# A change to a kernel

A Trainium2 kernel in raw Bass for eight cores. Each change is traced through the code before it is run; then its result is given, and at the end why.

## The inputs

From the reference program:

~~~python
D_MODEL = 1024
BATCH = 8
SEQ = 2048
DEPTH = 1
DEC_BATCH = 128
DEC_SEQ = 8
PAST_LEN = 16384
MIX_W = D_MODEL
LRU_W = MIX_W // 2
LRU_HEADS = 8
LRU_HD = LRU_W // LRU_HEADS
LRU_C = 8.0
CONV_W = 4
POOL_W = MIX_W - LRU_W
POOL_WINDOWS = (2, 4, 8, 16)
POOL_GROUPS = len(POOL_WINDOWS)
POOL_GW = POOL_W // POOL_GROUPS
POOL_BUF = max(POOL_WINDOWS) - 1
D_FF = ((8 * D_MODEL // 3 + 127) // 128) * 128
FFN_CONV_W = 3
EPS = 1e-6
def setup_inputs(seed: int = 0) -> dict:
    key = jax.random.key(seed)
    ks = iter(jax.random.split(key, 40))
    f32 = jnp.float32
    def nrm(shape, s):
        return jax.random.normal(next(ks), shape, f32) * s
    L = DEPTH
    a0 = jax.random.uniform(next(ks), (L, LRU_W), f32, 0.9, 0.999)
    s = a0 ** (1.0 / LRU_C)
    lam = jnp.log(s) - jnp.log1p(-s)
    return {
        "x_prompt": nrm((BATCH, SEQ, D_MODEL), 1.0),
        "x_sample": nrm((DEC_BATCH, DEC_SEQ, D_MODEL), 1.0),
        "c_prompt": nrm((BATCH, D_MODEL), 1.0),
        "c_sample": nrm((DEC_BATCH, D_MODEL), 1.0),
        "state_conv": nrm((L, DEC_BATCH, CONV_W - 1, LRU_W), 1.0),
        "state_lru": nrm((L, DEC_BATCH, LRU_W), 0.5),
        "state_pool": nrm((L, DEC_BATCH, POOL_BUF, POOL_W), 1.0),
        "state_ffn_conv": nrm((L, DEC_BATCH, FFN_CONV_W - 1, 2 * D_FF), 1.0),
        "w_ada": nrm((L, D_MODEL, 6 * D_MODEL), D_MODEL ** -0.5),
        "b_ada": nrm((L, 6 * D_MODEL), 0.01),
        "g_pre1": 1.0 + nrm((L, D_MODEL), 0.1),
        "w_in": nrm((L, D_MODEL, 2 * LRU_W + POOL_W), D_MODEL ** -0.5),
        "w_conv": nrm((L, CONV_W, LRU_W), CONV_W ** -0.5),
        "b_conv": nrm((L, LRU_W), 0.01),
        "w_a": nrm((L, LRU_HEADS, LRU_HD, LRU_HD), LRU_HD ** -0.5),
        "b_a": nrm((L, LRU_W), 0.01),
        "w_i": nrm((L, LRU_HEADS, LRU_HD, LRU_HD), LRU_HD ** -0.5),
        "b_i": nrm((L, LRU_W), 0.01),
        "lam": lam,
        "w_pool": nrm((L, POOL_GROUPS, POOL_GW, POOL_GW), POOL_GW ** -0.5),
        "pool_scale": 1.0 + nrm((L, POOL_W), 0.1),
        "w_out": nrm((L, LRU_W + POOL_W, D_MODEL), (LRU_W + POOL_W) ** -0.5),
        "g_post1": 1.0 + nrm((L, D_MODEL), 0.1),
        "g_pre2": 1.0 + nrm((L, D_MODEL), 0.1),
        "w_up": nrm((L, D_MODEL, 2 * D_FF), D_MODEL ** -0.5),
        "w_fconv": nrm((L, FFN_CONV_W, 2 * D_FF), FFN_CONV_W ** -0.5),
        "b_fconv": nrm((L, 2 * D_FF), 0.01),
        "w_down": nrm((L, D_FF, D_MODEL), D_FF ** -0.5),
        "g_post2": 1.0 + nrm((L, D_MODEL), 0.1),
    }
~~~

## The kernel

This version passes the check below. Parts that the changes do not touch are left out, as marked.

~~~python
import numpy as np
from contextlib import ExitStack
import concourse.bass as bass
import concourse.mybir as mybir
from concourse.bass_utils import run_bass_kernel_spmd
F32 = mybir.dt.float32
BF16 = mybir.dt.bfloat16
AF = mybir.ActivationFunctionType
ALU = mybir.AluOpType
NCORES = 8
D = 1024
SEQ = 2048
DFF = 2816
NJ = 22
TM = 512
NPT = SEQ // TM
NT = NPT + 1
NS = 17
# ... lines 19 to 21 left out
HS = 2 + SEQ
HB = HS + 160
HC = HB + 17
NU = NJ * NT
EPS = 1e-6
# ... lines 27 to 29 left out
SC, SL, SP_, PC, PL, PP, NSM = 0, 192, 256, 1216, 1228, 1232, 1292
# ... lines 31 to 41 left out
class Step:
    def __init__(self, sem):
        self.sem = sem
        self.n = 0
    def inc(self, ins):
        ins.then_inc(self.sem, 1)
        self.n += 1
        return self.n
# ... lines 50 to 57 left out
def build_nc():
    nc = bass.Bass("TRN2", target_bir_lowering=False)
    def din(name, shape, dt=F32):
        return nc.dram_tensor(name, list(shape), dt, kind="ExternalInput").ap()
    def dout(name, shape, dt=F32):
        return nc.dram_tensor(name, list(shape), dt, kind="ExternalOutput").ap()
# ... lines 64 to 79 left out
    yp = dout("yp", [SEQ, D])
    ys = dout("ys", [128, D])
# ... lines 82 to 85 left out
    with ExitStack() as st:
        def at(name, off, shape, dt=F32):
            return nc.alloc_sbuf_tensor_at("sb_" + name, list(shape), dt, offset=BASE + off)
        def sem(name):
            return st.enter_context(nc.semaphore(name))
# ... lines 91 to 99 left out
        w_in_sb = at("w_in_sb", 43584, [128, 12, 8, 128], BF16)
# ... lines 101 to 103 left out
        SC1 = at("SC1", 87616, [128, 1024])
        SC2 = at("SC2", 91712, [128, 1024])
        G1 = at("G1", 95808, [128, 1024])
        hb = at("hb", 99904, [128, 4, 1024], BF16)
# ... lines 108 to 111 left out
        bF = at("bF", 136768, [128, 12, 17])
# ... lines 113 to 121 left out
        xr = at("xr", 188256, [128, 2, 1024])
        xn = at("xn", 196448, [128, 2, 1024])
        rt = at("rt", 204640, [128, 2, 1024])
        stage = at("stage", 7936, [128, 2, 8, 1024], BF16)
        bada = at("bada", 40960, [12, 512])
        silu = at("silu", 2080, [128, 8, 17], BF16)
        sel = at("sel", 2368, [12, 12, 17])
        onerow = at("onerow", 3200, [17, 128])
# ... lines 130 to 135 stand in the diff
        acc = at("acc", 157248, [128, 3, 2, 512])
        stF = at("stF", 169536, [128, 2, NJ, 17, 2])
        NWA = 18
        wdA = at("wdA", 175520, [128, NWA, 1024], BF16)
        wdB = at("wdB", 149056, [128, NJ - NWA, 1024], BF16)
        G2 = at("G2", 16384, [128, 2, 1024])
        x1l = at("x1l", 24576, [128, 4, 1024])
        rt2 = at("rt2", 157248, [128, 2, 1024])
        ps = st.enter_context(nc.psum_tensor("ps", [128, 8, 512], F32))
        d_vecs, d_cst, d_bada, d_sel, d_stm, d_stf = [sem("d_" + n) for n in ("vecs", "cst", "bada", "sel", "stm", "stf")]
        d_gb = [sem("d_gb%d" % i) for i in range(2)]
        d_ada = [sem("d_ada%d" % i) for i in range(2)]
        d_win = [sem("d_win%d" % i) for i in range(2)]
        d_wg, d_wpool, d_wout = sem("d_wg"), sem("d_wpool"), sem("d_wout")
        d_xn = [sem("d_xn%d" % i) for i in range(2)]
        d_x0 = [sem("d_x0%d" % i) for i in range(2)]
        d_xr = [sem("d_xr%d" % i) for i in range(2)]
        d_x1 = [sem("d_x1%d" % i) for i in range(2)]
        d_ms = [sem("d_ms%d" % i) for i in range(2)]
        d_mS1, d_mG, d_mS2 = sem("d_mS1"), sem("d_mG"), sem("d_mS2")
        d_wu = [sem("d_wu%d" % i) for i in range(4)]
# ... lines 157 to 162 stand in the diff
            sem("a_" + n) for n in ("ch", "silu", "bc", "be", "dv", "id", "P", "xc", "gg", "th", "a", "em", "rW", "r2", "r1", "T", "Z", "acc", "gelu", "rF")]
        v_ch, v_init, v_oh, v_dv, v_ada, v_bin, v_sb, v_n1, v_xc, v_pz, v_bt, v_hr, v_mix, v_rw, v_x1, v_n2, v_hw, v_hs, v_c, v_FS, v_F = [
            sem("v_" + n) for n in ("ch", "init", "oh", "dv", "ada", "bin", "sb", "n1", "xc", "pz", "bt", "hr", "mix", "rw", "x1", "n2", "hw", "hs", "c", "FS", "F")]
        g_hc, g_hp, g_tc, g_tp, g_xcb, g_a2, g_hs, g_ms, g_f = [
            sem("g_" + n) for n in ("hc", "hp", "tc", "tp", "xcb", "a2", "hs", "ms", "f")]
        def v_conv(q, k):
            return vecs[:, V_CONV + q * 6 + k: V_CONV + q * 6 + k + 1]
        def v_ffn(h, j, k):
            o = V_FFN + (h * NJ + j) * 4 + k
# ... lines 172 to 176 left out
        def stat(base, i, n=1):
            return stats[:, base + i:base + i + n]
        S_N1, S_W, S_N2, S_F = 0, 17, 34, 51
# ... lines 180 to 195 left out
        def bank2(lo):
            return ps[:, lo:lo + 2, :].rearrange("p a b -> p (a b)")
        def x_rows(k, i):
            if k == 0 and i >= 2:
                return x0b[:, i - 2, :], d_x0[i - 2], 16
            return xn[:, i % 2, :], d_xn[i % 2], 16 * (2 * k + i // 2 if k else 1)
        def turn_bank(n):
            return ps[:, n % 2, :].bitcast(BF16)
        def w_bank(k, i):
            return 6 if k == NPT else (0, 6, 2, 4)[i]
        PARTS = (1, 0, 2, 4, 3, 5)
# ... lines 207 to 215 stand in the diff
            j, r = divmod(n, NT)
            return (j, r) if j == 0 else (j, NPT if r == 0 else r - 1)
        def mixed(j):
            return NPT if j == 0 else NT * j
# ... lines 220 to 223 left out
        def u_ps(n, h, shift):
            b = ps[:, 2 * (n % 4) + h, :]
# ... lines 226 to 233 left out
        def u_pair(n):
            r = 2 * (n % 4)
            return ps[:, r:r + 2, 0:170].rearrange("p h (s w) -> p h s w", w=10)
        def u_of(i):
            return NT * (NJ - 1) + 1 + min(NPT - 1, ((i + 1) * 128 - 1) // STEP)
        def d_bank(i):
            return 2 * ((NU + i) % 4)
        def pe_prog(pe):
            need = Need(pe)
            def ada(pi):
                lo = ada_bank(pi)
# ... lines 245 to 254 stand in the diff
                    need(v_ada, 5)
                if pi in (1, 4):
                    for c in range(8):
                        for k in range(8):
                            ins = pe.matmul(ps[:, lo, c * 17:(c + 1) * 17], lhsT=stage[:, pi % 2, k, c * 128:(c + 1) * 128], rhs=silu[:, k, :],
                                            start=(k == 0), stop=(k == 7))
                    ins.then_inc(p_ada, 1)
                    return
                need(d_bada, 16)
                need(d_sel, 16)
                for half in range(2):
                    pe.matmul(ps[0:17, lo + half, :], lhsT=sel[:, 2 * PARTS[pi] + half, :], rhs=bada[:, :], start=True, stop=False)
                    for k in range(8):
                        ins = pe.matmul(ps[0:17, lo + half, :], lhsT=silu[:, k, :], rhs=stage[:, pi % 2, k, half * 512:(half + 1) * 512],
                                        start=False, stop=(k == 7))
                ins.then_inc(p_ada, 1)
# ... lines 271 to 286 stand in the diff
            def P(k, g):
                N = seqs(k)[0]
                need(d_win[1], 16)
                need(a_gg, 4 * k + 3 + g // 2)
                for kk in range(8):
                    ins = pe.matmul(ps[:, 2 + g, 0:N], lhsT=w_in_sb[:, 8 + g, kk, :], rhs=hT[:, kk, 0:N], start=(kk == 0), stop=(kk == 7))
                ins.then_inc(p_P, 1)
            def Q(k, q):
                N = seqs(k)[0]
                need(d_win[0], 16)
# ... lines 297 to 303 stand in the diff
                    need(a_gg, 4 * k + q - 1)
                for half, sg in ((0, p_X), (1, p_B)):
                    for kk in range(8):
                        ins = pe.matmul(ps[:, 2 + 2 * (q % 2) + half, 0:N], lhsT=w_in_sb[:, 4 * half + q, kk, :], rhs=hT[:, kk, 0:N],
                                        start=(kk == 0), stop=(kk == 7))
                    ins.then_inc(sg, 1)
            def gates(k, q):
# ... lines 311 to 319 stand in the diff
                ins.then_inc(p_Gt, 1)
            def Z(k, g):
# ... lines 322 to 329 stand in the diff
                need(a_Z, 4 * k + g - 1)
                pe.matmul(ps[:, 6 + g % 2, 0:N], lhsT=wpool_sb[:, g, :], rhs=pzin[:, g, 0:N], start=True, stop=True).then_inc(p_Z, 1)
            def W(k, i):
                lo = w_bank(k, i)
                need(d_wout, 16)
                need(a_Z, 4 * k + 4)
                need(v_mix, 4 * k + 4)
                if lo == 0:
                    need(a_T, last_turn(k))
                    need(v_ada, 6)
                elif lo == 6:
                    need(a_th, 4 * min(k + 1, NT - 1) + 4)
                else:
                    need(a_P, 4 * min(k + 1, NT - 1) + 4)
                for half in range(2):
                    for kk in range(8):
                        ins = pe.matmul(ps[:, lo + half, :], lhsT=mixT[:, kk, i * 128:(i + 1) * 128], rhs=w_out_sb[:, kk, half * 512:(half + 1) * 512],
                                        start=(kk == 0), stop=(kk == 7))
                ins.then_inc(p_W, 1)
            def T(key):
                kind, k, i = key
                n = TURN[key]
                need(a_id, 1)
                if kind == 1:
                    pe.wait_ge(v_n1, sub(k, i) + 1)
# ... lines 355 to 369 stand in the diff
                for c in range(8):
                    ins = pe.transpose(out=tb[:, c * 128:(c + 1) * 128], in_=hb[:, slot, c * 128:(c + 1) * 128], identity=identb[:])
                ins.then_inc(p_T, 1)
            def shift_up():
                need(d_wu[0], 16)
                need(g_ms, 1)
                need(v_rw, sub(NPT - 1, 3) + 1)
                need(a_P, 4 * NT)
                for h in range(2):
                    for kk in range(8):
                        ins = pe.matmul(ps[:, 4 + h, 0:17], lhsT=wu[:, 0, kk, h, :], rhs=h2T[:, kk, HB:HC], start=(kk == 0), stop=(kk == 7))
                ins.then_inc(p_be, 1)
            def U(n):
# ... lines 383 to 386 left out
                need(a_T, TURN[2, i, 3] if i < NPT else len(TURN))
                if n == 0:
                    need(a_T, TURN[2, NPT - 1, 3])
                if n == 1:
                    need(v_rw, sub(NPT - 1, 3) + 1)
                    need(a_P, 4 * NT)
                if n == 2:
                    need(a_be, 3)
                if n == 3:
                    need(v_rw, NS)
                for h in range(2):
# ... lines 398 to 400 left out
                    for kk in range(8):
                        ins = pe.matmul(ps[:, 2 * (n % 4) + h, 0:N], lhsT=wu[:, j % 4, kk, h, :], rhs=h2T[:, kk, c0:c0 + N], start=(kk == 0), stop=(kk == 7))
                    ins.then_inc(p_U, 1)
            def Dn(i):
                r = d_bank(i)
                need(d_wdA, 16)
                need(g_f, u_of(i) + 1)
# ... lines 408 to 413 stand in the diff
                    wd = wdA[:, j, :] if j < NWA else wdB[:, j - NWA, :]
                    for half in range(2):
                        ins = pe.matmul(ps[:, r + half, :], lhsT=fT[:, j, i * 128:(i + 1) * 128], rhs=wd[:, half * 512:(half + 1) * 512],
                                        start=(j == 0), stop=(j == NJ - 1))
# ... lines 418 to 434 stand in the diff
                    gates(k, 2)
                    P(k, 0)
                    P(k, 1)
                    gates(k, 3)
                    P(k, 2)
# ... lines 440 to 448 stand in the diff
                    if has(k - 1, i):
                        W(k - 1, i)
                if k < NT:
# ... lines 452 to 455 left out
                    for g in range(4):
                        Z(k, g)
# ... lines 458 to 463 stand in the diff
                U(n)
            T((2, NPT, 0))
            for n in range(4, NU):
                U(n)
            for i in range(NS):
                Dn(i)
        def act_prog(act):
            need = Need(act)
            ch = Step(a_ch)
            def rstd(base, i, n, c, done):
                act.wait_ge(a_ch, c)
                c = ch.inc(act.activation(out=stat(base, i, n), in_=stat(base, i, n), func=AF.Ln, scale=1.0 / D, bias=EPS))
                act.wait_ge(a_ch, c)
                act.activation(out=stat(base, i, n), in_=stat(base, i, n), func=AF.Exp, scale=-0.5).then_inc(done, 1)
            def norm1(k, i0):
# ... lines 479 to 481 left out
                for i in range(i0, i0 + n):
                    rows, done, cnt = x_rows(k, i)
                    need(a_ch, ch.n)
# ... lines 485 to 503 left out
            def evT(key):
                kind, k, i = key
# ... lines 506 to 509 left out
                src = turn_bank(n).rearrange("p (c t) -> p c t", c=8)
# ... lines 511 to 517 left out
                else:
                    need(g_ms, 1)
                    dst = h2T[:, :, HS:HB].rearrange("p c (s w) -> p c s w", w=10)
                    for c in range(8):
                        ins = act.copy(out=dst[:, c, :, 2:10], in_=src[:, c, :].rearrange("p (s w) -> p s w", w=8))
                    ins.then_inc(a_T, 1)
            def spread(pi, dst):
                act.wait_ge(p_bc, WIDE[pi] + 1)
                act.copy(out=dst[:], in_=bank2(wide_bank(pi))).then_inc(a_bc, 1)
# ... lines 527 to 538 left out
            def evQ(k, q):
# ... lines 540 to 552 left out
                act.activation(out=xc[:, q, 0:N], in_=ps[:, b, 0:N], func=AF.Identity, scale=v_conv(q, 3),
                               bias=dvec[:, 24 + q:25 + q] if k < NPT else v_conv(q, 4)).then_inc(a_xc, 1)
# ... lines 555 to 557 left out
                act.activation(out=gg[:, q, 0:N], in_=ps[:, b + 1, 0:N], func=AF.Gelu_apprx_tanh,
                               bias=bF[:, 4 + q, 0:1] if k < NPT else 0.0).then_inc(a_gg, 1)
            def tanh(k, q):
                N = seqs(k)[0]
# ... lines 562 to 566 left out
            def decay(k, q):
                if not has(k):
                    return
                N = seqs(k)[0]
                act.wait_ge(a_th, 4 * k + q + 1)
                act.activation(out=thr[:, q, 0:N], in_=thr[:, q, 0:N], func=AF.Exp, scale=hcl(q), bias=hcl(q)).then_inc(a_a, 1)
            def mult(k, p):
                if not has(k):
                    return
                N = seqs(k)[0]
# ... lines 577 to 581 left out
            def evZ(k, g):
                N = seqs(k)[0]
# ... lines 584 to 596 left out
            def shifted_bias(j):
# ... lines 598 to 605 left out
                act.copy(out=shup[:], in_=ps[:, r:r + 2, o:o + 17]).then_inc(a_be, 1)
                for h in range(2):
                    src = ps[:, r + h, o:o + 1]
                    act.activation(out=beff[:, j % 2, h:h + 1], in_=src, func=AF.Identity, scale=wsum[:, h, j:j + 1], bias=v_ffn(h, j, 3)).then_inc(a_be, 1)
            def conv0(n):
# ... lines 611 to 613 left out
                for h in range(2):
                    act.wait_ge(p_U, 2 * n + h + 1)
                    need(g_f, n - 2)
                    need(v_hr, 4 * NT)
                    if i == NPT:
                        need(v_hw, j + 1)
                        bias = v_ffn(h, j, 3)
                    else:
                        need(a_be, 3 * j + 3)
                        bias = beff[:, j % 2, h:h + 1]
                    act.activation(out=u_acc(n, h), in_=u_ps(n, h, 0), func=AF.Identity, scale=v_ffn(h, j, 2), bias=bias).then_inc(a_acc, 1)
# ... lines 625 to 627 left out
            def resF(i):
                act.wait_ge(p_D, i + 1)
                need(v_F, i - 1)
                if i == 0:
                    need(g_f, NU)
                c = ch.inc(act.activation(out=rt2[:, i % 2, :], in_=bank2(d_bank(i)), func=AF.Square, accum_out=stat(S_F, i)))
                rstd(S_F, i, 1, c, a_rF)
            act.dma_start(out=bada[:], in_=bada_d).then_inc(d_bada, 16)
            act.dma_start(out=sel[:].rearrange("p a b -> p (a b)"), in_=sel_d).then_inc(d_sel, 16)
            act.dma_start(out=xr[0:17, 0, :], in_=gvec_d[0:1, :].to_broadcast([17, D])).then_inc(d_gb[0], 16)
# ... lines 638 to 643 stand in the diff
            spread(0, SC1)
            for i in range(4):
                evT((1, 0, i))
            setup2()
            for k in range(NT):
# ... lines 649 to 663 left out
                decay(k, 2)
                decay(k, 3)
                sqW(k - 1, 1)
# ... lines 667 to 675 stand in the diff
                norm2(k - 1, 1)
                sqW(k - 1, 2)
                norm1(k + 1, 2)
# ... lines 679 to 683 left out
                norm2(k - 1, 2)
                norm2(k - 1, 3)
                evT((1, k + 1, 2))
# ... lines 687 to 692 stand in the diff
            conv0(1)
            norm2(NPT, 0)
            gelu(0)
# ... lines 696 to 698 left out
            gelu(2)
            evT((2, NPT, 0))
            for n in range(4, NU):
# ... lines 702 to 709 stand in the diff
            def setup():
                c = ch.inc(v.memset(onerow[:], 0.0))
                v.wait_ge(v_ch, c)
                v.memset(onerow[0:1, :], 1.0).then_inc(v_oh, 1)
            def setup2():
                v.wait_ge(d_vecs, 16)
                taps = vecs[:, V_FFN:V_FFN + 176].rearrange("p (h j k) -> p h j k", h=2, k=4)
                c = ch.inc(v.tensor_tensor(out=wsum[:], in0=taps[:, :, :, 0], in1=taps[:, :, :, 1], op=ALU.add))
                v.wait_ge(v_ch, c)
                v.tensor_tensor(out=wsum[:], in0=wsum[:], in1=taps[:, :, :, 2], op=ALU.add)
                v.tensor_scalar(out=dv4[:, 0, :], in0=vg3[:, :, 0], scalar1=0.5, scalar2=None, op0=ALU.mult)
                v.tensor_scalar(out=dv4[:, 1, :], in0=vg3[:, :, 1], scalar1=0.5, scalar2=None, op0=ALU.mult).then_inc(v_dv, 1)
                v.wait_ge(a_dv, 1)
                v.tensor_scalar(out=dv4[:, 3, :], in0=dvec[:, 20:24], scalar1=-4.0, scalar2=None, op0=ALU.mult).then_inc(v_dv, 1)
# ... lines 724 to 731 stand in the diff
                        need(p_bc, r - 1)
                    out = rt[0:17, r % 2, :]
                    need(d_gb[r % 2], 16 * (1 + r // 2))
                    if pi in (0, 3):
                        v.scalar_tensor_tensor(out=out, in0=src, scalar=1.0, in1=xr[0:17, r % 2, :], op0=ALU.add, op1=ALU.mult).then_inc(v_ada, 1)
                    else:
                        v.tensor_tensor(out=out, in0=src, in1=xr[0:17, r % 2, :], op=ALU.mult).then_inc(v_ada, 1)
                    return
                need(d_vecs, 16)
                src = ps[:, lo, 0:136].rearrange("p (c s) -> p c s", c=8)
                o = V_BADA + (0 if pi == 1 else 8)
                bias = vecs[:, o:o + 8].unsqueeze(2).to_broadcast([128, 8, 17])
                v.tensor_tensor(out=shT[:] if pi == 1 else sh2T[:], in0=src, in1=bias, op=ALU.add).then_inc(v_ada, 1)
# ... lines 745 to 751 stand in the diff
                taps = vecs[:, V_CONV:V_CONV + 24].rearrange("p (q k) -> p q k", k=6)
                c = ch.inc(v.tensor_tensor(out=dvec[:, 24:28], in0=bF[:, 0:4, 0], in1=taps[:, :, 3], op=ALU.mult))
                v.wait_ge(v_ch, c)
                v.tensor_tensor(out=dvec[:, 24:28], in0=dvec[:, 24:28], in1=taps[:, :, 4], op=ALU.add).then_inc(v_bin, 1)
            def seq_bias(c, bank, done, cnt):
                v.wait_ge(done, cnt)
                p3 = v3(ps[:, bank, 0:128], NPT)
                v.tensor_tensor(out=p3, in0=p3, in1=bF[:, c, 1:17].unsqueeze(2).to_broadcast([128, 16, 8]), op=ALU.add).then_inc(v_sb, 1)
            def n1(k, i):
# ... lines 761 to 765 left out
                else:
                    need(a_bc, 1)
                if sub(k, i) >= 2:
                    need(p_T, TURN[(1, k, i - 2) if i >= 2 else (1, k - 1, i + 2)])
                v.scalar_tensor_tensor(out=hb[:, i % 2, :], in0=x_rows(k, i)[0], scalar=stat(S_N1, sub(k, i)), in1=SC1[:], op0=ALU.mult, op1=ALU.mult).then_inc(v_n1, 1)
            def pool_adds(k, g):
# ... lines 772 to 775 left out
                v.wait_ge(a_P, 4 * k + g + 1)
# ... lines 777 to 780 left out
                lo = 16 - w
                for l in range(1, g + 2):
                    sh = 2 ** (l - 1)
                    lo = lo + sh
# ... lines 785 to 789 left out
                ins = v.scalar_tensor_tensor(out=v3(pzin[:, g, 0:N], k), in0=cur[:, :, 15:15 + TS], scalar=1.0 / w, in1=e3[:, :, 15:15 + TS],
# ... lines 791 to 811 left out
            def btA(k, q):
                if not has(k):
                    return
                N = seqs(k)[0]
# ... lines 816 to 818 left out
            def btB(k, q):
# ... lines 820 to 824 left out
                if k < NPT:
                    v.tensor_tensor(out=thi[:, q, 0:N], in0=thi[:, q, 0:N], in1=mbuf[:, q, 0:N], op=ALU.mult).then_inc(v_bt, 1)
# ... lines 827 to 835 left out
            def scan(k, q):
                if not has(k):
                    return
                N = seqs(k)[0]
# ... lines 840 to 842 left out
                v.tensor_tensor_scan(out=xc[:, q, 0:N], data0=thr[:, q, 0:N], data1=thi[:, q, 0:N], initial=init, op0=ALU.mult, op1=ALU.add).then_inc(v_hr, 1)
            def mix(k, q):
                if not has(k):
                    return
                N = seqs(k)[0]
# ... lines 848 to 850 left out
                v.tensor_tensor(out=mixT[:, q, 0:N], in0=xc[:, q, 0:N], in1=gg[:, q, 0:N], op=ALU.mult).then_inc(v_mix, 1)
            def resid(k, i):
# ... lines 853 to 856 left out
                need(*((d_mG, 16) if k == NPT else (a_bc, 2)))
                if s >= 2:
                    need(v_x1, s - 1)
# ... lines 860 to 866 stand in the diff
            def n2(k, i):
                if not has(k, i):
                    return
                s = sub(k, i)
                v.wait_ge(a_r2, s + 1)
                need(v_x1, s + 1)
# ... lines 873 to 879 stand in the diff
                need(d_stf, 16)
                need(a_be, 3 * j + 3)
                c = ch.inc(v.tensor_tensor(out=u_pair(n), in0=u_pair(n), in1=shup[:].unsqueeze(3).to_broadcast([128, 2, 17, 10]), op=ALU.add))
# ... lines 883 to 888 left out
            def taps(n):
                j = u_ji(n)[0]
                c = [0, 0]
                for h in range(2):
                    v.wait_ge(a_acc, 2 * n + h + 1)
                    a = u_acc(n, h)
                    c[h] = ch.inc(v.scalar_tensor_tensor(out=a, in0=u_ps(n, h, 1), scalar=v_ffn(h, j, 1), in1=a, op0=ALU.mult, op1=ALU.add))
                for h in range(2):
                    v.wait_ge(v_ch, c[h])
                    a = u_acc(n, h)
                    v.scalar_tensor_tensor(out=a, in0=u_ps(n, h, 2), scalar=v_ffn(h, j, 0), in1=a, op0=ALU.mult, op1=ALU.add).then_inc(v_c, 1)
# ... lines 900 to 905 left out
            def resF(i):
                v.wait_ge(a_rF, i + 1)
                need(d_G2, 32)
                v.scalar_tensor_tensor(out=rt2[:, i % 2, :], in0=bank2(d_bank(i)), scalar=stat(S_F, i), in1=G2[:, i // 16, :], op0=ALU.mult, op1=ALU.mult).then_inc(v_FS, 1)
# ... lines 910 to 915 stand in the diff
            n1(0, 1)
            ev_ada(1)
            n1(0, 2)
            n1(0, 3)
            ev_bin(0)
            v.memset(stM[:, PC:NSM], 0.0).then_inc(v_init, 1)
            setup2()
            for k in range(NT):
                for q in range(4):
                    if k == NPT:
# ... lines 926 to 941 stand in the diff
                for q in range(4):
                    btA(k, q)
# ... lines 944 to 955 left out
                scan(k, 3)
                resid(k - 1, 2)
# ... lines 958 to 976 stand in the diff
                need(p_ada, pi - 1)
                g.dma_start(out=stage[:, pi % 2], in_=w_ada[PARTS[pi]].rearrange("k p n -> p k n")).then_inc(d_ada[pi % 2], 16)
            def halo_p(k, c):
                need(v_init, 1)
                need(v_pz, 4 * k + c - 1)
                if k < NPT:
                    need(g_tp, 4 * (k - 1) + c + 1)
                    src = stM[:, PP + c * 15: PP + (c + 1) * 15].rearrange("p (s r) -> p s r", s=1)
                else:
                    need(d_stm, 16)
                    need(g_tp, 4 * k + c - 1)
                    src = stM[:, SP_ + c * 240: SP_ + (c + 1) * 240].rearrange("p (s r) -> p s r", r=15)
                g.tensor_copy(out=pool3(k, c)[:, :, 0:15], in_=src).then_inc(g_hp, 1)
            def tail_p(k, c):
                TS = seqs(k)[2]
                g.wait_ge(a_P, 4 * k + c + 1)
                g.wait_ge(g_hp, 4 * k + c + 1)
                if k < NPT:
                    dst = stM[:, PP + c * 15: PP + (c + 1) * 15].rearrange("p (s r) -> p s r", s=1)
                else:
                    dst = stM[:, SP_ + c * 240: SP_ + (c + 1) * 240].rearrange("p (s r) -> p s r", r=15)
                g.tensor_copy(out=dst, in_=pool3(k, c)[:, :, TS:TS + 15]).then_inc(g_tp, 1)
            def halo_c(k, q):
                need(v_init, 1)
                need(v_xc, 4 * k + q - 1)
                if k < NPT:
                    need(g_tc, 4 * (k - 1) + q + 1)
                    src = stM[:, PC + q * 3: PC + q * 3 + 3].rearrange("p (s r) -> p s r", s=1)
                else:
                    need(d_stm, 16)
                    src = stM[:, SC + q * 48: SC + (q + 1) * 48].rearrange("p (s r) -> p s r", r=3)
                g.tensor_copy(out=conv3(k, q)[:, :, 0:3], in_=src).then_inc(g_hc, 1)
            def tail_c(k, q):
                TS = seqs(k)[2]
                g.wait_ge(a_xc, 4 * k + q + 1)
                g.wait_ge(g_hc, 4 * k + q + 1)
                if k < NPT:
                    dst = stM[:, PC + q * 3: PC + q * 3 + 3].rearrange("p (s r) -> p s r", s=1)
                else:
                    dst = stM[:, SC + q * 48: SC + (q + 1) * 48].rearrange("p (s r) -> p s r", r=3)
                g.tensor_copy(out=dst, in_=conv3(k, q)[:, :, TS:TS + 3]).then_inc(g_tc, 1)
            def xcast(k, q):
                N = seqs(k)[0]
# ... lines 1020 to 1022 left out
            def decay2(k, q):
                if not has(k):
                    return
                N = seqs(k)[0]
                g.wait_ge(a_a, 4 * k + q + 1)
                need(v_bt, 4 * (k - 1) + q + 1)
                g.tensor_tensor(out=mbuf[:, q, 0:N], in0=thr[:, q, 0:N], in1=thr[:, q, 0:N], op=ALU.mult).then_inc(g_a2, 1)
# ... lines 1030 to 1038 left out
            def load_u(j):
                if j < 2:
                    need(p_P, 4 * NT)
                elif j < 4:
                    need(v_hr, 4 * NT)
                else:
                    need(p_U, 2 * NT * (j - 3))
                g.dma_start(out=wu[:, j % 4].rearrange("p k h c -> p (k h c)"), in_=w_up[j]).then_inc(d_wu[j % 4], 16)
            def f(n):
                j, i = u_ji(n)
                c0, N = (STEP * i, STEP) if i < NPT else (STEP * NPT, NMIX)
                g.wait_ge(a_gelu, n + 1)
# ... lines 1051 to 1065 stand in the diff
                    g.wait_ge(v_ada, 5)
                    g.memset(h2T[:, :, HS:HB], 0.0)
                    for r in range(2):
                        g.tensor_scalar(out=h2T[:, :, r], in0=sh2T[:, :, 0], scalar1=-1.0, scalar2=None, op0=ALU.mult)
# ... lines 1070 to 1105 left out
            g.dma_start(out=wdA[:].rearrange("p j n -> p (j n)"), in_=w_down[:, 0:NWA * 1024]).then_inc(d_wdA, 16)
# ... lines 1107 to 1113 left out
        def sp_prog(sp):
# ... lines 1115 to 1121 left out
            def load_xr(k, i):
# ... lines 1123 to 1129 left out
                sp.dma_start(out=xr[:, i % 2, :], in_=src_x(k, i)).then_inc(d_xr[i % 2], 16)
            def spill(k, i):
                if not has(k, i):
                    return
                sp.wait_ge(v_x1, sub(k, i) + 1)
                sp.dma_start(out=x1scr[sub(k, i)], in_=xr[:, i % 2, :]).then_inc(d_x1[i % 2], 16)
            def sample_rows(dst, r, done):
                sp.dma_start(out=dst, in_=modscr[r, 1:17, :].unsqueeze(1).to_broadcast([16, 8, D])).then_inc(done, 16)
            def save_mod(pi):
                r = ROWS[pi]
                sp.wait_ge(v_ada, pi + 1)
                sp.dma_start(out=modscr[r], in_=rt[0:17, r % 2, :]).then_inc(d_ms[r % 2], 16)
            def load_g(gi, slot):
                sp.dma_start(out=xr[0:17, slot, :], in_=gvec_d[gi:gi + 1, :].to_broadcast([17, D])).then_inc(d_gb[slot], 16)
            sp.dma_start(out=cst[:], in_=cst_d).then_inc(d_cst, 16)
            sp.dma_start(out=vecs[:], in_=vecs_d).then_inc(d_vecs, 16)
            load_xn(0, 0)
            sp.dma_start(out=x0b[:, 0, :], in_=src_x(0, 2)).then_inc(d_x0[0], 16)
# ... lines 1148 to 1159 left out
            for k in range(1, NT + 1):
                if k == NPT - 1:
                    sp.wait_ge(p_ada, 6)
                    sp.wait_ge(p_bc, 3)
                    sp.wait_ge(p_bin, 2)
                    sp.wait_ge(g_ms, 1)
                    sp.dma_start(out=stM[:, 0:PC], in_=stm_in).then_inc(d_stm, 16)
                    sp.wait_ge(v_n1, 4 * NPT)
# ... lines 1168 to 1178 stand in the diff
                spill(k - 1, 1)
                load_xn(k + 1, 2)
                load_xn(k + 1, 3)
# ... lines 1182 to 1187 left out
            sp.wait_ge(v_bt, 4 * NT)
            sp.wait_ge(p_Gt, 4 * NT)
            sp.wait_ge(g_tc, 4 * NT)
            sp.dma_start(out=stF[:].rearrange("p h j s r -> p (h j s r)"), in_=stf_in).then_inc(d_stf, 16)
            sp.wait_ge(g_hs, 4 * NT)
            sp.wait_ge(g_tp, 4 * NT)
            sp.dma_start(out=st_out[:, 0:NSM], in_=stM[:]).then_inc(d_so, 16)
            sp.wait_ge(p_U, 2 * NU)
            sp.dma_start(out=G2[:, 0, :], in_=modscr[3, 0:1, :].to_broadcast([128, D])).then_inc(d_G2, 16)
            sample_rows(G2[:, 1, :], 3, d_G2)
            def load_x1(i):
                if i >= 4:
                    sp.wait_ge(d_y[i % 4], 16 * (i // 4))
# ... lines 1201 to 1203 left out
                sp.dma_start(out=x1l[:, i % 4, :], in_=x1scr[i]).then_inc(d_xl[i % 4], 16)
            for i in range(4):
                load_x1(i)
            sp.wait_ge(v_hs, NJ)
# ... lines 1208 to 1215 stand in the diff
            for i in range(4):
                sp.wait_ge(d_y[i], 16 * len(range(i, NS, 4)))
        with nc.Block() as block:
# ... lines 1219 to 1324 left out
~~~

## The check

Each version is built for the chip and then run in the instruction-level simulator with its race detector on. The run must end, and the outputs must be finite and agree with the reference within bounds. A version can fail by a data race, a semaphore race, a deadlock, NaN or inf, wrong values, a read of memory that it has not written, or a refusal by the build. The simulator fills memory that was never written with NaN and refuses most reads of bytes that still belong to an earlier tile. The race detector takes semaphore waits and drains, with what follows from them, as order. Queue order serves between TensorE's matmuls and transposes, except in the row-tile case below; on another engine it does not order a compute instruction's write after an earlier compute instruction's read, whatever the distance. It also counts as data races, when nothing orders them, two engines on one PSUM bank and 32-partition quadrant, reads included; two matmuls from different row tiles of one tiling mode into one bank and quadrant; and two Pool instructions in which different Q7 cores both read or both write the same 16 partitions, the cores being counted from each operand's start partition. A wait on an engine's compute instruction covers its earlier compute instructions. Most reads of SBUF or PSUM bytes last written under another tensor's name are refused, padding included.

## Change 1, to the kernel above

~~~diff
--- before.py
+++ after.py
@@ -130,6 +130,8 @@
         shT = at("shT", 3712, [128, 8, 17], BF16)
         sh2T = at("sh2T", 4000, [128, 8, 17], BF16)
         cst = at("cst", 128576, [128, NC_])
+        G1s = xn[:, 1, :]
+        SC2s = SC1
         x0b = at("x0b", 165440, [128, 2, 1024])
         fT = at("fT", 43584, [128, NJ, NS * 128], BF16)
         wu = at("wu", 140864, [128, 4, 8, 2, 128], BF16)
@@ -157,6 +159,7 @@
         d_wdA, d_wdB, d_G2, d_so = sem("d_wdA"), sem("d_wdB"), sem("d_G2"), sem("d_so")
         d_xl = [sem("d_xl%d" % i) for i in range(4)]
         d_y = [sem("d_y%d" % i) for i in range(4)]
+        d_ylast = sem("d_ylast")
         p_ada, p_bin, p_be, p_bc, p_T, p_P, p_X, p_B, p_Gt, p_Z, p_W, p_U, p_D = [
             sem("p_" + n) for n in ("ada", "bin", "be", "bc", "T", "P", "X", "B", "Gt", "Z", "W", "U", "D")]
         a_ch, a_silu, a_bc, a_be, a_dv, a_id, a_P, a_xc, a_gg, a_th, a_a, a_em, a_rW, a_r2, a_r1, a_T, a_Z, a_acc, a_gelu, a_rF = [
@@ -207,9 +210,9 @@
         ROWS = {0: 0, 2: 1, 3: 2, 5: 3}
         WIDE = {0: 0, 2: 1, 3: 2}
         def ada_bank(pi):
-            return {1: 4, 3: 6}.get(pi, 0)
+            return {1: 7, 2: 4, 3: 6}.get(pi, 0)
         def wide_bank(pi):
-            return 2 if pi == 3 else 0
+            return {2: 2, 3: 6}.get(pi, 0)
         def last_turn(k):
             return max(TURN[key] for kk in range(-1, k + 1) for key in turns(kk))
         def u_ji(n):
@@ -245,10 +248,9 @@
                 need(a_silu, 1)
                 need(d_ada[pi % 2], 16 * (pi // 2 + 1))
                 if pi == 2:
-                    need(a_T, last_turn(-1))
-                    need(a_bc, 1)
+                    need(a_P, 4)
                 elif pi == 3:
-                    need(a_th, 4)
+                    need(a_Z, 4)
                 elif pi == 4:
                     need(a_T, last_turn(0))
                 elif pi == 5:
@@ -271,16 +273,16 @@
             def shift_in(b):
                 need(v_ada, 2)
                 need(d_win[b], 16)
+                if b == 1:
+                    need(a_T, last_turn(-1))
                 for c in ((0, 1, 2, 3, 4, 5, 6, 7), (8, 9, 10, 11))[b]:
                     for k in range(8):
-                        ins = pe.matmul(ps[:, 6 + b, (c % 8) * 17:(c % 8 + 1) * 17], lhsT=w_in_sb[:, c, k, :], rhs=shT[:, k, :], start=(k == 0), stop=(k == 7))
+                        ins = pe.matmul(ps[:, (6, 0)[b], (c % 8) * 17:(c % 8 + 1) * 17], lhsT=w_in_sb[:, c, k, :], rhs=shT[:, k, :], start=(k == 0), stop=(k == 7))
                 ins.then_inc(p_bin, 1)
             def bcast(pi):
                 lo = wide_bank(pi)
                 need(v_oh, 1)
                 need(v_ada, pi + 1)
-                if pi == 3:
-                    need(a_P, 4)
                 for half in range(2):
                     ins = pe.matmul(ps[:, lo + half, :], lhsT=onerow[:, :], rhs=rt[0:17, ROWS[pi] % 2, half * 512:(half + 1) * 512], start=True, stop=True)
                 ins.then_inc(p_bc, 1)
@@ -297,7 +299,7 @@
                 if q < 2:
                     need(a_T, max(TURN[1, k, i] for i in range(nsub(k))))
                     if k == 1:
-                        need(a_bc, 3)
+                        need(a_bc, 2)
                     need(v_rw, sub(k - 2, 3) + 1)
                     need(a_P, 4 * k)
                 else:
@@ -311,9 +313,11 @@
                 N = seqs(k)[0]
                 need(d_wg, 16)
                 pe.wait_ge(g_xcb, 4 * k + q + 1)
-                need(v_bin, 2)
+                need(v_bin, 1)
                 need(a_th, 4 * k + q)
                 need(a_Z, 4 * k)
+                if k == 1:
+                    need(a_bc, 3)
                 need(v_rw, sub(k - 2, 1) + 1)
                 for gate in range(2):
                     ins = pe.matmul(ps[:, 6 + gate, 0:N], lhsT=wg_sb[:, 2 * q + gate, :], rhs=xcb[:, q % 2, 0:N], start=True, stop=True)
@@ -322,8 +326,6 @@
                 N = seqs(k)[0]
                 need(d_wpool, 16)
                 pe.wait_ge(v_pz, 4 * k + g + 1)
-                if k == 0:
-                    need(v_ada, 4)
                 need(a_th, 4 * k + 4)
                 if k >= 1:
                     need(v_rw, sub(k - 1, 1) + 1)
@@ -355,15 +357,15 @@
                 else:
                     pe.wait_ge(v_n2, sub(k, i) + 1)
                 need(a_T, n - 2)
+                if k == 1 and kind == 1:
+                    need(v_bin, 2)
                 if k == 0 and kind == 1:
                     need(a_bc, 1)
                 elif key == (2, NPT, 0):
                     need(v_c, 2)
                 else:
                     it = k - 1 if kind == 1 else k + 1
-                    if it == 0:
-                        need(a_bc, 2)
-                    else:
+                    if it >= 1:
                         need(v_rw, sub(it - 1, 0) + 1)
                 tb = turn_bank(n)
                 slot = 2 * (kind - 1) + i % 2
@@ -408,6 +410,14 @@
                 if i < 4:
                     need(v_c, 2 * (NU - 4 + i) + 2)
                 need(v_FS, i - 3)
+                if i == NS - 1:
+                    for half in range(2):
+                        for j in range(NJ):
+                            wd = wdA[:, j, :] if j < NWA else wdB[:, j - NWA, :]
+                            ins = pe.matmul(ps[:, r + half, :], lhsT=fT[:, j, i * 128:(i + 1) * 128], rhs=wd[:, half * 512:(half + 1) * 512],
+                                            start=(j == 0), stop=(j == NJ - 1))
+                        ins.then_inc(p_D, 1)
+                    return
                 for j in range(NJ):
                     if j == NWA:
                         need(d_wdB, 16)
@@ -418,17 +428,18 @@
                 ins.then_inc(p_D, 1)
             ada(0)
             bcast(0)
-            ada(1)
             for key in turns(-1):
                 T(key)
-            shift_in(0)
             for k in range(NT + 1):
                 if k < NT:
                     Q(k, 0)
                     Q(k, 1)
                     if k == 0:
+                        ada(1)
+                        shift_in(0)
+                    gates(k, 0)
+                    if k == 0:
                         shift_in(1)
-                    gates(k, 0)
                     Q(k, 2)
                     gates(k, 1)
                     Q(k, 3)
@@ -440,9 +451,6 @@
                     P(k, 3)
                     if k == 0:
                         ada(2)
-                        bcast(2)
-                        ada(3)
-                        bcast(3)
                     if k == 1:
                         ada(5)
                 for i in range(4):
@@ -458,6 +466,9 @@
                     for key in rest:
                         T(key)
                 if k == 0:
+                    bcast(2)
+                    ada(3)
+                    bcast(3)
                     ada(4)
             shift_up()
             for n in range(4):
@@ -638,6 +649,21 @@
             act.dma_start(out=xr[0:17, 1, :], in_=gvec_d[1:2, :].to_broadcast([17, D])).then_inc(d_gb[1], 16)
             act.dma_start(out=xn[:, 1, :], in_=src_x(0, 1)).then_inc(d_xn[1], 16)
             act.dma_start(out=x0b[:, 1, :], in_=src_x(0, 3)).then_inc(d_x0[1], 16)
+            def resF_last():
+                i = NS - 1
+                r = d_bank(i)
+                act.wait_ge(p_D, NS)
+                need(v_F, i - 1)
+                c = ch.inc(act.activation(out=rt2[:, i % 2, 0:512], in_=ps[:, r, :], func=AF.Square, accum_out=stat(S_F, i)))
+                act.wait_ge(a_ch, c)
+                c = ch.inc(act.activation(out=stat(S_F, i + 1), in_=stat(S_F, i), func=AF.Identity, scale=1.0 / D, bias=EPS))
+                act.wait_ge(p_D, NS + 1)
+                act.wait_ge(a_ch, c)
+                c = ch.inc(act.activation(out=rt2[:, i % 2, 512:1024], in_=ps[:, r + 1, :], func=AF.Square, accum_out=stat(S_F, i)))
+                act.wait_ge(a_ch, c)
+                c = ch.inc(act.activation(out=stat(S_F, i), in_=stat(S_F, i), func=AF.Ln, scale=1.0 / D, bias=stat(S_F, i + 1)))
+                act.wait_ge(a_ch, c)
+                act.activation(out=stat(S_F, i), in_=stat(S_F, i), func=AF.Exp, scale=-0.5).then_inc(a_rF, 1)
             setup()
             norm1(0, 0)
             norm1(0, 2)
@@ -667,9 +693,6 @@
                 mult(k, 0)
                 norm1(k + 1, 0)
                 mult(k, 1)
-                if k == 0:
-                    spread(2, G1)
-                    spread(3, SC2)
                 evT((1, k + 1, 0))
                 evT((1, k + 1, 1))
                 norm2(k - 1, 0)
@@ -687,6 +710,9 @@
                 evT((1, k + 1, 3))
                 evT((2, k - 1, 2))
                 evT((2, k - 1, 3))
+                if k == 0:
+                    spread(2, G1)
+                    spread(3, SC2)
             shifted_bias(0)
             sqW(NPT, 0)
             conv0(0)
@@ -702,8 +728,12 @@
                 conv0(n)
                 gelu(n - 1)
             gelu(NU - 1)
-            for i in range(NS):
+            for i in range(NS - 1):
                 resF(i)
+            resF_last()
+            act.wait_ge(v_F, NS + 1)
+            act.dma_start(out=ys[:, 512:1024], in_=x1l[:, (NS - 1) % 4, 512:1024]).then_inc(d_ylast, 16)
+            act.wait_ge(d_ylast, 16)
         def dve_prog(v):
             need = Need(v)
             ch = Step(v_ch)
@@ -724,8 +754,8 @@
             def ev_ada(pi):
                 v.wait_ge(p_ada, pi + 1)
                 lo = ada_bank(pi)
-                src = ps[0:17, lo:lo + 2, :].rearrange("p a b -> p (a b)")
                 if pi in ROWS:
+                    src = ps[0:17, lo:lo + 2, :].rearrange("p a b -> p (a b)")
                     r = ROWS[pi]
                     need(d_ms[r % 2], 16 * (r // 2))
                     if r >= 2:
@@ -745,7 +775,7 @@
             def ev_bin(b):
                 v.wait_ge(p_bin, b + 1)
                 if b == 1:
-                    v.tensor_copy(out=bF[:, 8:12, :], in_=ps[:, 7, 0:68].rearrange("p (c s) -> p c s", c=4)).then_inc(v_bin, 1)
+                    v.tensor_copy(out=bF[:, 8:12, :], in_=ps[:, 0, 0:68].rearrange("p (c s) -> p c s", c=4)).then_inc(v_bin, 1)
                     return
                 c = ch.inc(v.tensor_copy(out=bF[:, 0:8, :], in_=ps[:, 6, 0:136].rearrange("p (c s) -> p c s", c=8)))
                 v.wait_ge(v_ch, c)
@@ -860,7 +890,7 @@
                 else:
                     need(d_ms[i % 2], 32)
                     need(p_bc, 3)
-                v.scalar_tensor_tensor(out=rt[:, i % 2, :], in0=bank2(w_bank(k, i)), scalar=stat(S_W, s), in1=G1[:], op0=ALU.mult, op1=ALU.mult).then_inc(v_rw, 1)
+                v.scalar_tensor_tensor(out=rt[:, i % 2, :], in0=bank2(w_bank(k, i)), scalar=stat(S_W, s), in1=G1s if k == NPT else G1[:], op0=ALU.mult, op1=ALU.mult).then_inc(v_rw, 1)
                 v.wait_ge(v_rw, s + 1)
                 v.wait_ge(d_xr[i % 2], 16 * (2 * k + i // 2 + 1))
                 v.tensor_tensor(out=xr[:, i % 2, :], in0=rt[:, i % 2, :], in1=xr[:, i % 2, :], op=ALU.add).then_inc(v_x1, 1)
@@ -873,7 +903,7 @@
                 need(*((d_mS2, 16) if k == NPT else (a_bc, 3)))
                 if s >= 2:
                     need(p_T, TURN[(2, k, i - 2) if i >= 2 else (2, k - 1, i + 2)])
-                v.scalar_tensor_tensor(out=hb[:, 2 + i % 2, :], in0=xr[:, i % 2, :], scalar=stat(S_N2, s), in1=SC2[:], op0=ALU.mult, op1=ALU.mult).then_inc(v_n2, 1)
+                v.scalar_tensor_tensor(out=hb[:, 2 + i % 2, :], in0=xr[:, i % 2, :], scalar=stat(S_N2, s), in1=SC2s[:] if k == NPT else SC2[:], op0=ALU.mult, op1=ALU.mult).then_inc(v_n2, 1)
             def hwrite(n):
                 j = u_ji(n)[0]
                 v.wait_ge(p_U, 2 * n + 2)
@@ -910,6 +940,15 @@
                 v.wait_ge(v_FS, i + 1)
                 v.wait_ge(d_xl[i % 4], 16 * (i // 4 + 1))
                 v.tensor_tensor(out=x1l[:, i % 4, :], in0=rt2[:, i % 2, :], in1=x1l[:, i % 4, :], op=ALU.add).then_inc(v_F, 1)
+            def resF_last():
+                i = NS - 1
+                v.wait_ge(a_rF, i + 1)
+                for h in range(2):
+                    cols = slice(h * 512, (h + 1) * 512)
+                    v.scalar_tensor_tensor(out=rt2[:, i % 2, cols], in0=ps[:, d_bank(i) + h, :], scalar=stat(S_F, i), in1=G2[:, 1, cols], op0=ALU.mult, op1=ALU.mult).then_inc(v_FS, 1)
+                    v.wait_ge(v_FS, NS + h)
+                    v.wait_ge(d_xl[i % 4], 16 * (i // 4 + 1))
+                    v.tensor_tensor(out=x1l[:, i % 4, cols], in0=rt2[:, i % 2, cols], in1=x1l[:, i % 4, cols], op=ALU.add).then_inc(v_F, 1)
             setup()
             ev_ada(0)
             n1(0, 0)
@@ -926,16 +965,13 @@
                         seq_bias(q, 2 + 2 * (q % 2), p_X, 4 * k + q + 1)
                         seq_bias(4 + q, 3 + 2 * (q % 2), p_B, 4 * k + q + 1)
                     conv(k, q)
-                    if k == 0 and q == 1:
+                    if k == 0 and q == 2:
                         ev_bin(1)
                 if k == NPT:
                     for g in range(4):
                         seq_bias(8 + g, 2 + g, p_P, 4 * k + g + 1)
                 for g in range(4):
                     pool_adds(k, g)
-                if k == 0:
-                    ev_ada(2)
-                    ev_ada(3)
                 if k == 1:
                     ev_ada(5)
                 resid(k - 1, 0)
@@ -958,19 +994,23 @@
                 resid(k - 1, 3)
                 for q in range(4):
                     mix(k, q)
+                if k == 0:
+                    ev_ada(2)
                 n1(k + 1, 2)
                 n1(k + 1, 3)
                 n2(k - 1, 2)
                 n2(k - 1, 3)
                 if k == 0:
+                    ev_ada(3)
                     ev_ada(4)
             resid(NPT, 0)
             unit(0)
             n2(NPT, 0)
             for n in range(1, NU):
                 unit(n)
-            for i in range(NS):
+            for i in range(NS - 1):
                 resF(i)
+            resF_last()
         def pool_prog(g):
             need = Need(g)
             def ada(pi):
@@ -1051,15 +1091,15 @@
                 g.wait_ge(v_c, 2 * n + 2)
                 g.tensor_tensor(out=fT[:, j, c0:c0 + N], in0=acc[:, n % 3, 0, 0:N], in1=acc[:, n % 3, 1, 0:N], op=ALU.mult).then_inc(g_f, 1)
             ada(0)
-            ada(1)
             wi = w_in_sb[:].rearrange("p c k n -> p (c k n)")
             g.dma_start(out=wi[:, 0:8192], in_=w_in[:, 0:8192]).then_inc(d_win[0], 16)
+            ada(1)
             g.dma_start(out=wi[:, 8192:12288], in_=w_in[:, 8192:12288]).then_inc(d_win[1], 16)
             g.dma_start(out=wg_sb[:].rearrange("p k n -> p (k n)"), in_=wg_d).then_inc(d_wg, 16)
             g.dma_start(out=wpool_sb[:].rearrange("p k n -> p (k n)"), in_=wpool_d).then_inc(d_wpool, 16)
             ada(2)
+            ada(3)
             g.dma_start(out=w_out_sb[:].rearrange("p k n -> p (k n)"), in_=w_out).then_inc(d_wout, 16)
-            ada(3)
             for k in range(NT):
                 if k == 2:
                     g.wait_ge(p_ada, 6)
@@ -1168,11 +1208,10 @@
                     sp.wait_ge(d_ms[0], 32)
                     sp.wait_ge(d_ms[1], 32)
                     sample_rows(SC1[:], 0, d_mS1)
-                if k == NT:
-                    sp.wait_ge(v_rw, 4 * NPT)
-                    sample_rows(G1[:], 1, d_mG)
-                    sp.wait_ge(v_n2, 4 * NPT)
-                    sample_rows(SC2[:], 2, d_mS2)
+                    sample_rows(G1s, 1, d_mG)
+                if k == NPT:
+                    sp.wait_ge(v_n1, NS)
+                    sample_rows(SC2s[:], 2, d_mS2)
                 load_xr(k - 1, 0)
                 load_xr(k - 1, 1)
                 spill(k - 1, 0)
@@ -1208,8 +1247,10 @@
             sp.dma_start(out=st_out[:, NSM:NST], in_=stF[:].rearrange("p h j s r -> p (h j s r)")).then_inc(d_so, 16)
             for i in range(NS):
                 sp.wait_ge(v_F, i + 1)
-                dst = ys if i == NS - 1 else yp[i * 128:(i + 1) * 128, :]
-                sp.dma_start(out=dst, in_=x1l[:, i % 4, :]).then_inc(d_y[i % 4], 16)
+                if i == NS - 1:
+                    sp.dma_start(out=ys[:, 0:512], in_=x1l[:, i % 4, 0:512]).then_inc(d_y[i % 4], 16)
+                else:
+                    sp.dma_start(out=yp[i * 128:(i + 1) * 128, :], in_=x1l[:, i % 4, :]).then_inc(d_y[i % 4], 16)
                 if i >= 1 and i + 3 < NS:
                     load_x1(i + 3)
             sp.wait_ge(d_so, 32)
~~~

### Trace

1. The diff, in order.
 - Aliases: `G1s = xn[:, 1, :]` and `SC2s = SC1`, both in SBUF; new semaphore `d_ylast`.
 - `ada_bank`: pi 1 goes to bank 7, pi 2 to banks 4 and 5. `wide_bank`: pi 2 to banks 2 and 3, pi 3 to 6 and 7.
 - PE waits in `ada`, `shift_in` (second half to bank 0), `bcast`, `Q`, `gates`, `Z` and `T`.
 - `Dn`: the last tile is split by half, so `p_D` ends at 18.
 - PE order: `ada(1)` and `shift_in(0)` go after `Q(0, 1)`, `shift_in(1)` after `gates(0, 0)`, and `bcast(2)`, `ada(3)`, `bcast(3)` to the end of trip 0.
 - ACT: `resF_last`, the two `spread` calls later, and an output DMA.
 - DVE: `ev_bin(1)` reads bank 0; resid and n2 use the aliases; `resF_last`; later `ev_ada(2)` and `ev_ada(3)`; `ev_bin(1)` after q 2.
 - Pool: order of the weight loads.
 - SP: earlier sample rows, and the last store halved.

2. Aliases. Who writes `G1s`, and when? SP does, inside `if k == NPT - 1`, after `sp.wait_ge(v_n1, 4 * NPT)`, which is 16. Prompt rows of `xn` slot 1 are read by n1 with i = 1 or 3, all within the first 16 n1. The sample sub-tile is only i = 0, slot 0. resid for k = 4 waits `(d_mG, 16)` before reading. The bytes keep the name `xn`. The two `d_ms` waits of 32 cover rows 0 to 3 of `modscr`. `SC2s`: SP waits `v_n1` at NS = 17, the last n1, which is the last reader of `SC1`; n2 then needs `d_mS2` 16. Both close.

3. PSUM banks of the prologue. `ada(0)` and `bcast(0)` use 0 and 1. `Q(0,0)` uses 2 and 3, `Q(0,1)` 4 and 5. `ada(1)` writes bank 7, and `shift_in(0)` writes bank 6 after `need(v_ada, 2)`. `gates(0, 0)` overwrites 6 and 7: bank 6 is read by `ev_bin(0)`, covered by `need(v_bin, 1)`; bank 7 is read by `ev_ada(1)`, covered by the `v_ada` 2 that `shift_in(0)` took earlier on the same queue. `shift_in(1)` writes bank 0 after `need(a_T, last_turn(-1))`. The later turns into that bank wait `v_bin` 2. No bank conflict here.

4. Order of the prologue, PE against DVE. PE now runs `ada(0)`, `bcast(0)`, the turns of `turns(-1)`, then in trip 0 `Q(0, 0)`, `Q(0, 1)`, `ada(1)`, `shift_in(0)`. Before the change `ada(1)` stood between `bcast(0)` and the turns. `p_ada` is raised only by `ada`, so it is 1 after `ada(0)` and becomes 2 only when `ada(1)` finishes.

5. DVE's prologue is not touched by any hunk: `setup()`, `ev_ada(0)`, `n1(0, 0)`, `n1(0, 1)`, `ev_ada(1)`, `n1(0, 2)`, `n1(0, 3)`, `ev_bin(0)`. The hunk at 910 ends with `n1(0, 0)`, and the next begins at 926, inside the loop, so these five lines stand as printed. `ev_ada(1)` opens with `v.wait_ge(p_ada, pi + 1)`, that is `p_ada` at 2. It comes before `n1(0, 2)` and `n1(0, 3)`.

6. Does PE need `n1(0, 2)` before `ada(1)`? `T` with kind 1 has `pe.wait_ge(v_n1, sub(k, i) + 1)`, so turns i = 2 and 3 wait for `v_n1` at 3 and 4. The body of `turns` is left out, but `Q(0, 0)` settles it: with q = 0 it takes `need(a_T, max(TURN[1, k, i] for i in range(nsub(k))))`, the highest turn of tile 0. ACT evacuates the four with `for i in range(4): evT((1, 0, i))`, so tile 0 has four sub-tiles. Those evacuations need the transposes of all four rows, and those need `v_n1` at 4.

7. Values at the standstill. DVE has done `ev_ada(0)`, `n1(0, 0)` and `n1(0, 1)`: `v_ada` = 1, `v_n1` = 2, and it waits for `p_ada` >= 2. PE has done `ada(0)`, `bcast(0)` and the turns of i = 0 and 1: `p_ada` = 1, and it waits for `v_n1` >= 3 in the turn of i = 2. Can PE reach `ada(1)` past that wait? The Trainium skill's TensorE page lets the queue pull LDWEIGHTS ahead only, and keeps MATMULs in program order; the explicit wait stands in the PE program ahead of them. Can DVE go past its wait? The PSUM page calls VectorE's queue strict FIFO. No other line raises `p_ada` or `v_n1`. The cycle is `n1(0, 2)` behind `ev_ada(1)`, behind `ada(1)`, behind `Q(0, 0)`, behind `n1(0, 2)`.

8. Could another engine break it? ACT waits in `evT((1, 0, 2))` for that transpose. Pool loads `stage` for pi 1 after the first `w_in` part; its completion does not help, since `ada(1)` is not reached. Pool's `ada(2)` waits on `p_ada` 1 at most, and its `ada(3)` on 2, so Pool stops there as well. SP raises neither semaphore.

9. Later parts, briefly. In `ada(2)`, banks 4 and 5 are guarded by `need(a_P, 4)`. `bcast(2)` needs `v_ada` 3 and writes 2 and 3, which P filled; `a_P` 4 was taken. `ada(3)` takes `a_Z` 4 for banks 6 and 7. `bcast(3)` overwrites 6 and 7 only after `v_ada` 4. `gates` at k = 1 needs `a_bc` 3, and `Q` at k = 1 needs `a_bc` 2 for banks 2 and 3.

10. The tail. `p_D` reaches 17 after the first half of the last tile and 18 after the second; `resF_last` waits NS = 17 and NS + 1 = 18. `v_F` goes 17 then 18; SP stores the first half after 17 and ACT the second after 18. `stat(S_F, i + 1)` is column 51 + 17 = 68 of `stats`, whose declared width is left out. The sum is sum1/D + EPS as bias, plus sum2/D, under Ln, which keeps the value. Nothing of this is reached.

11. Weighing. The wait cycle of steps 5 to 7 lies in the first microseconds and depends on no timing: every schedule meets it. Nothing earlier in the run reads wrong bytes. The forecast is that PE and DVE stop for ever in the prologue, with `p_ada` at 1 and `v_n1` at 2.

Verdict before the run: it deadlocks (chance of passing: 2 in 100).

### Result

The version deadlocked.

~~~text
DeadlockException: Deadlock detected!
simulate(): machine quiescent with 5 timeline(s) still parked — deadlock:
  Core 0: DVE waits for PE, PE waits for DVE.
  Core 0: DVE is stuck at I-6440 (EventSemaphore, just before kernel.py:774): p_ada (Sem145) is 1 and must be >= 2. PE I-262 (Matmult, kernel.py:261) would add 1, but comes 118 instructions after I-144, where PE is stuck; 4 more instructions would add to it.
  Core 0: PE is stuck at I-144 (EventSemaphore, just before kernel.py:373): v_n1 (Sem185) is 2 and must be >= 3. DVE I-6445 (TensorScalarPtr, kernel.py:800) would add 1, but comes 5 instructions after I-6440, where DVE is stuck; 14 more instructions would add to it.
  Core 0: ACT is stuck at I-4531 (EventSemaphore, just before kernel.py:524): p_T (Sem149) is 2 and must be >= 3. PE I-153 (Matmult, kernel.py:373) would add 1, but comes 9 instructions after I-144, where PE is stuck; 31 more instructions would add to it.
  Core 0: PL is stuck at I-8444 (EventSemaphore, just before kernel.py:1018): p_ada (Sem145) is 1 and must be >= 2. PE I-262 (Matmult, kernel.py:261) would add 1, but comes 118 instructions after I-144, where PE is stuck; 4 more instructions would add to it.
  Core 0: SP is stuck at I-9232 (EventSemaphore, just before kernel.py:1181): v_ada (Sem182) is 1 and must be >= 3. DVE I-6442 (TensorTensor, kernel.py:774) would add 1, but comes 2 instructions after I-6440, where DVE is stuck; 4 more instructions would add to it.
~~~

## Trying a fix

Steps 5 to 7 found this. DVE waits in `ev_ada(1)` for `p_ada` 2 while PE waits in a turn for `v_n1` 3, which `n1(0, 2)` raises. `ev_ada(1)` must follow `n1(0, 3)`, matching the moved `ada(1)`; returning `ada(1)` would undo the change.

~~~diff
--- before.py
+++ after.py
@@ -954,7 +954,7 @@
             n1(0, 0)
             n1(0, 1)
-            ev_ada(1)
             n1(0, 2)
             n1(0, 3)
+            ev_ada(1)
             ev_bin(0)
             v.memset(stM[:, PC:NSM], 0.0).then_inc(v_init, 1)
~~~

The four `n1` now need only the first turns, so PE passes `Q(0, 0)` and `Q(0, 1)` and reaches `ada(1)`; `ev_ada(1)` then releases `shift_in(0)`, and `ev_bin(0)` follows. The main risk is in the left-out SP prologue: if a load of tile 1 rows stands behind `save_mod(2)` or `save_mod(3)`, the later `ev_ada(2)` and `ev_ada(3)` can close a second cycle with `n1(1, i)`. That keeps the chance moderate. Chance of passing: 57 in 100.

The patched version passed the check.

The run confirms that the cycle is gone and that no second one shows; the patched version was not run on a chip. The patch cures the fault: no `n1` of tile 0 now stands behind the wait for `p_ada` 2, and `ada(1)` keeps its new place. Returning `ada(1)` before the turns is another way; it would undo one part, not "the change". "Need only the first turns" is false: `n1` also has `need(a_bc, 1)`. The forecast's SP risk guessed at left-out lines.

## Why change 1 failed

The deciding rule comes from the code's waits and the message: each engine takes its waits in program order, so a wait must not stand ahead of work that its own producer needs. Before the change, `ada(1)` stood ahead of the turns and protected these lines.

On a chip (not run) the same unsatisfiable waits would hang; the Trainium skill's hang page names them as a usual cause.

The trace in hindsight. The forecast was right, and by the real cause. Step 5, on the unmoved `ev_ada(1)`, with step 6 decided it. Step 7's values match the message, as do step 8's Pool stop at `ada(3)` and its ACT stop in `evT((1, 0, 2))`.

Step 6 did without the omitted body of `turns`, by the `a_T` wait in `Q(0, 0)`; step 7's place for PE, in the turn of sub-tile 2, is borne out by the message. Step 10 left the width of `stats` open; the failing run never got there, but the patched version passed with that tail unchanged. Step 11's "first microseconds" was a guess. No second fault was named, and the patched version's run showed none.

To carry over. When a change moves a producer later on one engine's queue, follow the consumer's wait on the other engine and check that nothing queued behind that wait is needed before the producer's new place.
